# A change to a kernel

A Trainium2 kernel in raw Bass. Each change is traced through the code before it is run; then its result is given, and at the end why.

## The inputs

From the reference program:

~~~python
D_MODEL = 1024
BATCH = 1
SEQ = 256
DEPTH = 1
DEC_BATCH = 1
DEC_SEQ = 1024
PAST_LEN = 256
GRID_W = 64
HEAD_DIM = 64
D_A = 512
H_A = D_A // HEAD_DIM
D_B = 512
H_B = D_B // HEAD_DIM
R_DECAY = 64
R_ICLR = 64
R_GATE = 128
WIN_ROWS = 8
WIN_COLS = 16
D_FF = 2816
N_MOD = 6
D_IN = 3 * D_A + R_DECAY + R_ICLR + R_GATE + 3 * D_B + 2 * D_MODEL
EPS = 1e-6
GN_EPS = 64e-5
DECAY_SCALE = 0.606531
NEG_INF = -1e30
Q_BLOCK = 128
ATTN_SCALE = HEAD_DIM ** -0.5
kernel_name = "hybrid_rwkv7_natten_prefix_denoise_step"
_drawn_inputs = setup_inputs
def setup_inputs(seed: int = 0) -> dict:
    key = jax.random.key(seed)
    ks = jax.random.split(key, 31)
    nrm = lambda i, shape, scale=1.0: scale * jax.random.normal(ks[i], shape, jnp.float32)
    conv_center = jnp.array([0.0, 1.0, 0.0], jnp.float32)[None, :, None]
    return {
        'x_prompt': nrm(0, (BATCH, SEQ, D_MODEL)),
        'x_sample': nrm(1, (DEC_BATCH, DEC_SEQ, D_MODEL)),
        'c': nrm(2, (DEC_BATCH, D_MODEL)),
        'cache_k': nrm(3, (DEC_BATCH, DEPTH, H_B, PAST_LEN, HEAD_DIM)),
        'cache_v': nrm(4, (DEC_BATCH, DEPTH, H_B, PAST_LEN, HEAD_DIM)),
        'state_rwkv': nrm(5, (DEC_BATCH, DEPTH, 2, H_A, HEAD_DIM, HEAD_DIM), 0.5),
        'c_ctx': nrm(6, (D_MODEL,)),
        'norm1_g': 1.0 + nrm(7, (DEPTH, D_MODEL), 0.02),
        'norm2_g': 1.0 + nrm(8, (DEPTH, D_MODEL), 0.02),
        'w_ada': nrm(9, (DEPTH, D_MODEL, N_MOD * D_MODEL), 0.5 * D_MODEL ** -0.5),
        'b_ada': nrm(10, (DEPTH, N_MOD * D_MODEL), 0.01),
        'w_in': nrm(11, (DEPTH, D_MODEL, D_IN), D_MODEL ** -0.5),
        'conv_rkv': conv_center + nrm(12, (DEPTH, 3, 3 * D_A), 0.3),
        'decay_w0': nrm(13, (DEPTH, 2, D_A), 0.5),
        'decay_up': nrm(14, (DEPTH, 2, R_DECAY, D_A), 0.5 * R_DECAY ** -0.5),
        'iclr_a0': nrm(15, (DEPTH, 2, D_A), 0.5),
        'iclr_up': nrm(16, (DEPTH, 2, R_ICLR, D_A), 0.5 * R_ICLR ** -0.5),
        'gate_up': nrm(17, (DEPTH, R_GATE, D_A), R_GATE ** -0.5),
        'k_k': 0.85 + nrm(18, (DEPTH, D_A), 0.1),
        'k_a': 1.0 + nrm(19, (DEPTH, D_A), 0.1),
        'r_k': nrm(20, (DEPTH, H_A, HEAD_DIM), 0.5),
        'gn_w': 1.0 + nrm(21, (DEPTH, D_A), 0.02),
        'gn_b': nrm(22, (DEPTH, D_A), 0.01),
        'rel_bias': nrm(23, (DEPTH, H_B, 2 * WIN_ROWS - 1, 2 * WIN_COLS - 1), 0.5),
        'w_out_a': nrm(24, (DEPTH, D_A, D_MODEL), D_A ** -0.5),
        'w_out_b': nrm(25, (DEPTH, D_B, D_MODEL), D_B ** -0.5),
        'w_out': nrm(26, (DEPTH, D_MODEL, D_MODEL), D_MODEL ** -0.5),
        'w_ffn_up': nrm(27, (DEPTH, D_MODEL, 2 * D_FF), D_MODEL ** -0.5),
        'conv_ffn': conv_center + nrm(28, (DEPTH, 3, D_FF), 0.3),
        'w_ffn_down': nrm(29, (DEPTH, D_FF, D_MODEL), D_FF ** -0.5),
        'norm_f_g': 1.0 + nrm(30, (D_MODEL,), 0.02),
    }
def setup_inputs(seed=0):
    import zlib
    import numpy as np
    out = dict(_drawn_inputs(seed))
    spreads = {}
    factors = {'cache_k': 52.024,
     'cache_v': 43.92,
     'state_rwkv': 8.0,
     'norm2_g': 8.0,
     'k_k': 11.069,
     'gn_w': 33.308,
     'gn_b': 63.964,
     'rel_bias': 58.749,
     'norm_f_g': 2.749}
    for name, (base, spread) in spreads.items():
        noise = np.random.default_rng([zlib.crc32(name.encode()), seed]).standard_normal(out[name].shape)
        drawn = base * np.exp(spread * noise) if base else spread * noise
        out[name] = __import__('jax').numpy.asarray(drawn.astype(out[name].dtype))
    for name, factor in factors.items():
        out[name] = (out[name] * factor).astype(out[name].dtype)
    return out
~~~

## The kernel

This version passes the check below. Parts that the changes do not touch are left out, as marked.

~~~python
import concourse.bass as bass
from concourse import mybir
from concourse.alu_op_type import AluOpType as ALU
from contextlib import ExitStack, contextmanager
import numpy as np
F32 = mybir.dt.float32
F32R = mybir.dt.float32r
ACT = mybir.ActivationFunctionType
AX = mybir.AxisListType
P = 128
D = 1024
KB = D // P
CTX, LAT = 256, 1024
T = CTX + LAT
TB = T // P
HD = 64
NP = 4
# ... lines 18 to 22 left out
NDR = 2 * WIN_R - 1
NDC = 2 * WIN_C - 1
# ... lines 25 to 28 left out
C = 64
NC_CTX, NC = CTX // C, T // C
HB = C // 2
SEGS = [(0, 256), (256, 512), (768, 512)]
B_Q, B_K, B_V, B_GA, B_GB = 14, 18, 22, 26, 34
# ... lines 34 to 47 left out
        at, n = CONSTS[name]
# ... lines 49 to 60 left out
    before = [s < t, s > t]
# ... lines 62 to 75 left out
class Steps:
    def __init__(self, eng, sem):
        self.eng, self.sem, self.base, self.n = eng, sem, 0, 0
    def step(self, ins):
        ins.then_inc(self.sem, 1)
        self.n += 1
# ... lines 82 to 88 left out
        before = self.n
# ... lines 90 to 96 left out
def build(nc, dram):
    ctx = ExitStack()
    with ctx:
        def sem(name):
            return ctx.enter_context(nc.semaphore(name))
        WORDS = 53200
        MEMORY_AT = -(-nc.sbuf_base // 32) * 32
        placed = []
        PS = ctx.enter_context(nc.psum_tensor("PS", [P, 8, 512], F32))
# ... lines 106 to 115 left out
        class Space:
            def __init__(self, at):
                self.at = at
            def __call__(self, *dims, dtype=F32):
                v = view(self.at, *dims, dtype=dtype)
                self.at += int(np.prod(dims))
                return v
# ... lines 123 to 143 left out
        gram_mask = const("gram", NP, 2, 64)
        gram_far = const("gram_far", NP, 2, 64)
        near = const("near", 2, HB)
        eye = const("eye")
# ... lines 148 to 153 left out
        RING = WORDS - 6 * KB * P
# ... lines 155 to 163 left out
        LO_AT = AFTER_YB + 12 * T
        h_full = view(LO_AT, KB, T)
        hL = view(LO_AT, KB, T, dtype=F32R)
        UPPER = LO_AT + KB * T
# ... lines 168 to 235 left out
        def unit_keys(u):
# ... lines 237 to 239 left out
            src = [(vtok, 2 + r0 // 2 + b) for b in range(4)] if r0 % 2 == 0 else \
# ... lines 241 to 244 left out
        rkv = s3(12, T)
# ... lines 246 to 257 left out
        NX = 4 * NP
# ... lines 259 to 272 left out
        E = g3(2, NX, C)
        PX2 = g3(NX, C)
        MS = PX2
        KS = g3(NX, C)
        Bp = g3(NX, C)
        assert g3.at == LO_AT, (g3.at, LO_AT)
        g3 = Space(UPPER + T)
# ... lines 280 to 285 stand in the diff
        Bt, Kt = wk(2 * NP, C), wk(2 * NP, C)
        Vt = wk(2 * NP, C)
        Q = wk(2 * NP, C)
        FY = wk(2 * 2, NP, C)
# ... lines 290 to 301 stand in the diff
        A_, R_, B_, K_ = range(4)
        wk = Space(RING)
        SI = wk(2 * NP, C)
        S0 = wk(2 * NP, C)
        NUNIT = 2 * NC
        yb_kept = sem("yb_kept")
        w_in = [sem(f"w_in{s}") for s in range(2)]
        w_split, w_used = sem("w_split"), sem("w_used")
        TILES = [12] + list(range(4, 8)) + list(range(4)) + list(range(8, 12)) + [13] + list(range(B_GA, B_GA + 2 * KB))
        CONVS, XG, GATES = range(1, 13), 13, range(14, 30)
# ... lines 312 to 318 stand in the diff
        inv_back, inv_in = sem("inv_back"), sem("inv_in")
        kksq_ready, kksum_done, norm_ready, inv_ready, kk_ready = (
            sem(n) for n in ("kksq_ready", "kksum_done", "norm_ready", "inv_ready", "kk_ready"))
        code_done, sig_done, e_ready, exps_done, keys_ready = (
# ... lines 323 to 335 stand in the diff
        var_done, gn_done, gn_out, gate_done, ya_ready = (
            sem(n) for n in ("var_done", "gn_done", "gn_out", "gate_done", "ya_ready"))
        def chunk_at(d, i):
            if d == 0:
                return i * C
            return (NC_CTX - 1 - i) * C if i < NC_CTX else (NC_CTX + NC - 1 - i) * C
# ... lines 342 to 345 left out
        def halves(j, h):
            return slice(64 * h, 64 * h + 64), slice(64 * (h ^ j % 2), 64 * (h ^ j % 2) + 64)
        def two_banks(b, at=0):
            return PS[:, b:b + 2, at:at + NP * C].rearrange("p e (k t) -> p e k t", t=C)
        def by_parity(v):
            return v.rearrange("p (k e) t -> p e k t", e=2)
# ... lines 352 to 387 left out
        WF = WO + KB // 2
        NG = FB // 2
# ... lines 390 to 410 left out
        def _(sp):
# ... lines 412 to 433 left out
            def attention(i):
# ... lines 435 to 443 left out
                for hh in range(2):
                    rb = dram["rel"]
                    win = rb[bass.ds(i * (2 * NDR * NDC) + hh * NDR * NDC, 1)]
                    src = bass.AP(win.tensor, win.offset, [[1, 64], [NDC, NDR], [1, 64]])
# ... lines 448 to 472 left out
            kept = dram["rkv_kept"].rearrange("p (n t) -> p n t", t=T)
            def store_tile(t):
                if t in CONVS:
                    sp.wait_ge(conv_done, t)
                    dst = kept[:, TILES[t], :]
                else:
                    sp.wait_ge(z_out, t + 1)
                    dst = dram["sxg_kept"] if t == XG else dram["gates_kept"][t - GATES[0]]
                sp.dma_start(dst, stage[:, t % 2, :]).then_inc(stage_out[t % 2], 16)
            def load_keys(u):
# ... lines 483 to 486 left out
                for j in range(NP):
                    sp.dma_start(KS.rearrange("p (c j) t -> p j c t", j=NP)[:, j],
                                 kept[:, 4 + j, at:at + 4 * C].rearrange("p (c t) -> p c t", t=C)).then_inc(ks_in, 16)
            def load_reads(u):
# ... lines 491 to 494 left out
                for c in range(4):
                    sp.dma_start(RS[c // 2][:, c % 2 * NP:(c % 2 + 1) * NP, :], kept[:, 0:4, at + c * C:at + (c + 1) * C]).then_inc(rs_in, 16)
            def store_operands(u):
                _, d, at = window(u)
                sp.wait_ge(keys_ready, u + 1)
                for n, src in ((A_, E[:, 0]), (R_, E[:, 1]), (B_, Bp), (K_, SG[:, 0])):
                    sp.dma_start(dram["ops_kept"][d, :, at // C:at // C + 4, n * NP * C:(n + 1) * NP * C],
                                 src.rearrange("p (c j) t -> p c (j t)", j=NP)).then_inc(ops_out, 16)
            def store_blocks(u):
                b, d, _ = window(u)
                sp.wait_ge(ms_copied, u + 1)
                for q in range(4):
                    at = d * 64 + q * NX
                    sp.dma_start(dram["blocks_kept"][b, at:at + NX, :].rearrange("x (s t) -> s x t", t=HB),
                                 MS[HB * q:HB * q + HB, :, HB * (q % 2):HB * (q % 2) + HB]).then_inc(m_out, 16)
# ... lines 510 to 516 stand in the diff
                for d in range(2):
                    at = window(2 * b + d)[2] // C * NP * HB
# ... lines 519 to 527 stand in the diff
                    sp.wait_ge(gk_done, i)
                sp.wait_ge(ops_out, 128 * (i // 4 + 1))
                for d in range(2):
                    sp.dma_start(FX[:, 2 * d:2 * d + 2].rearrange("p a j t -> p (a j t)"),
                                 dram["ops_kept"][d, :, chunk_at(d, i) // C, 0:2 * NP * C]).then_inc(fx_in, 16)
            def load_keys_b(i):
                if i >= 1:
                    sp.wait_ge(bk_done, i)
                for d in range(2):
                    sp.dma_start(FBK[:, 2 * d:2 * d + 2].rearrange("p a j t -> p (a j t)"),
                                 dram["ops_kept"][d, :, chunk_at(d, i) // C, 2 * NP * C:4 * NP * C]).then_inc(fbk_in, 16)
            def load_values(i):
                if i >= 1:
                    sp.wait_ge(vt_done, i)
# ... lines 542 to 559 stand in the diff
                    if u >= 1:
                        store_operands(u - 1)
                    if u < NG_UNITS:
                        load_keys(u)
                if t - 1 in UNIT_SLOT:
                    load_reads((t - 1 - UNIT_SLOT[0]) // 2)
                if t + 3 < len(TILES):
                    load_tile((t + 3) % 2, w_in_block(TILES[t + 3]), t + 2)
                if t >= 2:
# ... lines 569 to 578 stand in the diff
                    load_grams(0)
                    load_keys_b(0)
                    load_values(0)
                if t == 29:
                    sp.wait_ge(w_split, len(TILES) - 1)
                    sp.dma_start(SI, dram["state"].rearrange("d j p k -> p (d j) k")).then_inc(state_in, 16)
            def load_mix(n, q):
                if n >= 1:
# ... lines 587 to 608 stand in the diff
            sp.wait_ge(rh_out, NC)
            sp.wait_ge(s_ready, NC)
            sp.dma_start(sxg, dram["sxg_kept"]).then_inc(gate_in, 16)
            sp.wait_ge(st_read, 2)
# ... lines 613 to 666 left out
        def _(pe):
            mm = pe.matmul
# ... lines 669 to 786 left out
            def products(b, lhs, rhs):
                for j in range(2 * NP):
                    ins = by_head(j, bank(b)[:, j, :], lhs[:, j, :], rhs[:, j, :])
                return ins
# ... lines 791 to 808 left out
            def near_gram(u):
                d = u % 2
                out = PS[:, 6:8, :].rearrange("p e (x t) -> p e x t", t=C)
                lhs, rhs = (Bp, E[:, 0]) if d == 0 else (E[:, 0], Bp)
# ... lines 813 to 883 left out
            Y_BANK, STATE_BANK, RHS_BANK, TURN_BANK = 0, 6, 2, 4
            def at_bank(b, j):
                return two_banks(b)[:, j % 2, j // 2, :]
            def outputs_of_state():
                for j in ODD + EVEN:
                    for h in range(2):
                        f, _ = halves(j, h)
                        ins = mm(at_bank(Y_BANK, j)[f], S[f, j, :], FY[f, 2 * (j // NP) + 1, j % NP, :], start=j < 2, stop=False,
# ... lines 892 to 906 stand in the diff
                    for j in range(2 * NP):
                        for h in range(2):
# ... lines 909 to 914 stand in the diff
                    for h in range(2):
                        f, t = halves(j, h)
                        ins = mm(at_bank(RHS_BANK, j)[t], FY[f, 2 * (j // NP), j % NP, :], S[f, j, :], start=j < 2, stop=False,
                                 skip_group_check=True)
                return ins
            def rhs_of_values(group):
                for j in group:
                    for h in range(2):
                        _, t = halves(j, h)
                        ins = mm(at_bank(RHS_BANK, j)[t], GK[t, 0, j, :], Vt[t, j, :], start=False, stop=True, skip_group_check=True)
                return ins
            def hold(*waits):
# ... lines 927 to 933 stand in the diff
                hold((fx_in, loads), (fbk_in, loads))
                gram(0, 2).then_inc(gb_done, 1)
                if not first:
                    hold((u_out, i), (ys_done, i))
                    outputs_of_tokens().then_inc(y_done, 1)
                    state_update().then_inc(st_done, 1)
                    hold((vt_out, i))
                gram(1, 4).then_inc(gk_done, 1)
                if not first:
# ... lines 943 to 954 stand in the diff
                rhs_of_values(EVEN)
                hold((rh_begun, after))
                rhs_of_values(ODD).then_inc(rh_done, 1)
                hold((bk_out, after))
                outputs_of_state().then_inc(ys_done, 1)
            pe.wait_ge(z_out, len(TILES))
# ... lines 961 to 976 stand in the diff
            pe.wait_ge(u_out, NC)
            pe.wait_ge(ys_done, NC)
# ... lines 979 to 981 left out
            pe.wait_ge(s_ready, NC)
            pe.wait_ge(rh_out, NC)
            for j in range(NP):
                if j >= 1:
                    pe.wait_ge(yc_ready, 3 * j)
                for g, (t0, n) in enumerate(SEGS):
                    mm(PS[:, g, 0:n], same, ya[:, j, t0:t0 + n], start=True, stop=True).then_inc(mean_done, 1)
# ... lines 989 to 991 left out
                for g, (t0, n) in enumerate(SEGS):
                    mm(PS[:, 3 + g, 0:n], same, kTr[:, j, t0:t0 + n], start=True, stop=True).then_inc(mean_done, 1)
# ... lines 994 to 1017 left out
            def first(n):
# ... lines 1019 to 1106 left out
            def ffn_down(i, slots):
                tile, _ = down_at(i)
                last = isinstance(i, int) and i == NG
# ... lines 1110 to 1154 left out
        def _(act):
# ... lines 1156 to 1178 left out
            def attention(i):
                for g, (t0, n) in enumerate(SEGS):
                    act.wait_ge(proj_done, i * PROJ + 1 + g + 1)
                    src = PS[:, g, 0:n].rearrange("p (u t) -> p u t", t=64)
                    dst = qbd[:, t0 // 64:(t0 + n) // 64, :]
# ... lines 1184 to 1335 left out
            def flat(v):
                return v.rearrange("p j n -> p (j n)")
            def act_u(n):
                act.wait_ge(u_done, n + 1)
                act.activation(flat(U), PS[:, 6, :], ACT.Copy).then_inc(u_out, 1)
            def keep_grams(i):
                act.wait_ge(fx_in, 32 * (i + 1))
                if i >= 1:
                    act.wait_ge(ys_done, i)
                act.activation(FY, FX, ACT.Copy).then_inc(fy_ready, 1)
            def act_pair(i):
# ... lines 1347 to 1349 left out
                if i == 0:
                    act.wait_ge(st_turned, 1)
                    act.activation(flat(S0), PS[:, 6, :], ACT.Copy).then_inc(st_read, 1)
                act.wait_ge(bk_done, i + 1)
                if i >= 1:
                    act.wait_ge(st_done, i)
                A.step(act.activation(by_parity(Bt), two_banks(0), ACT.Copy))
                act.activation(by_parity(Kt), two_banks(0, NP * C), ACT.Copy).then_inc(bk_out, 1)
# ... lines 1358 to 1364 stand in the diff
            for i in range(NC):
                act_pair(i)
            act_u(NC - 1)
            act.wait_ge(st_turned, 2)
            act.activation(flat(SI), PS[:, 6, :], ACT.Copy).then_inc(st_read, 1)
# ... lines 1370 to 1375 left out
            for g, (t0, n) in enumerate(SEGS):
                act.wait_ge(inv_back, g + 1)
                act.activation(norm8b[0:8, t0:t0 + n], PS[0:8, g, 0:n], ACT.Copy).then_inc(inv_in, 1)
            def first(n):
                return isinstance(n, int) and n == 0
            for k in range(KB):
                act.wait_ge(mix_ready, k + 1)
                act.activation(mixH[:, k, :], mix[:, k, :], ACT.Copy).then_inc(mix_rounded, 1)
# ... lines 1384 to 1396 left out
            def ffn_values(i, odd, slot):
                f = i * 2 + odd
                _, used = up_at(i, odd)
                act.wait_ge(w_used, used + 1)
                if not first(i):
                    act.wait_ge(uconv_ready, f - 1)
                for g, (t0, m) in enumerate(SEGS):
                    at = t0 + (1 if g == 0 else 2)
                    ins = act.activation(upad[:, odd, at:at + m], PS[:, g, 0:m], ACT.Copy)
                    if g < 2:
                        A.step(ins)
                    else:
                        ins.then_inc(u_copied, 1)
                act.wait_ge(uconv_ready, f + 1)
# ... lines 1411 to 1417 stand in the diff
                for i, even_slot in ((j * 2 + 1, 2), (j * 2 + 2, 1)):
                    ffn_values(i, 0, even_slot)
# ... lines 1420 to 1432 left out
        def _(dve):
            V = Steps(dve, dve_steps)
            stt, tt, ts = dve.scalar_tensor_tensor, dve.tensor_tensor, dve.tensor_scalar
# ... lines 1436 to 1438 left out
            tt(silu, cond_sig, cond_raw, ALU.mult).then_inc(cond_ready, 1)
# ... lines 1440 to 1477 left out
            def attention(i):
# ... lines 1479 to 1499 left out
                for t in range(NU + 3):
# ... lines 1501 to 1524 left out
                    if t >= 3:
                        u = t - 3
                        dve.wait_ge(o_done, i * NU + u + 2)
                        for h in range(2):
                            dst = ybT[:, bass.ds(i, 1), u * 64:(u + 1) * 64].rearrange("p a t -> p (a t)")
# ... lines 1530 to 1561 left out
            def flat(v):
                return v.rearrange("p j n -> p (j n)")
# ... lines 1564 to 1579 left out
            def unit_keys(u):
# ... lines 1581 to 1596 left out
                for n in range(2):
                    part = E[:, 1, n * NX // 2:(n + 1) * NX // 2, :]
                    ins = tt(part, RS[n], part, ALU.mult)
                    if n == 0:
                        V.step(ins)
                    else:
                        ins.then_inc(keys_ready, 1)
# ... lines 1604 to 1610 stand in the diff
                for p in rows:
                    n = HB - p
                    tmp = X_TMP[:, 0:p * n].rearrange("p (s t) -> p s t", t=n)
                    V.link(tt(tmp, M32[:, 0:p, p:p + 1].to_broadcast([P, p, n]), X32[:, p:p + 1, p:HB].to_broadcast([P, p, n]), ALU.mult))
                    V.link(tt(X32[:, 0:p, p:HB], X32[:, 0:p, p:HB], tmp, ALU.add))
            def end_solve():
                dve.tensor_copy(M32, X32.rearrange("p s t -> p t s")).then_inc(solve_done, 1)
            ROWS_BACK = list(range(HB - 1, 0, -1))
            dve.wait_ge(yb_kept, 16)
            V.link(ts(ka_rest, par("k_a"), -1.0, 1.0, ALU.mult, ALU.add))
            for t in range(1, len(TILES) + 1):
# ... lines 1622 to 1625 left out
                if t - 1 in UNIT_SLOT:
                    if t - 1 == UNIT_SLOT[0]:
                        dve.wait_ge(cleared, 3)
                    unit_sums((t - 1 - UNIT_SLOT[0]) // 2)
                if t - 1 in CONVS:
# ... lines 1631 to 1637 stand in the diff
                    if t == SOLVE_SLOT[b][1]:
                        solve(ROWS_BACK[15:])
                        end_solve()
# ... lines 1641 to 1654 stand in the diff
                    at = chunk_at(d, n)
                    yc = by_parity(ya[:, :, at:at + C])
                    tt(yc, yc, two_banks(0)[:, :, 2 * d:2 * d + 2, :], ALU.add).then_inc(y_out, 1)
            def dve_state(n):
# ... lines 1659 to 1661 left out
                last = S if n != NC_CTX - 1 else S_KEPT
                ends = [PEND[:, 2 * (n // 4) + d, (n % 4 if d == 0 else 3 - n % 4) * NP:(n % 4 if d == 0 else 3 - n % 4) * NP + NP] for d in range(2)]
                for d in range(2):
# ... lines 1665 to 1667 left out
                    else:
                        ins.then_inc(s_ready, 1)
                if last is S_KEPT:
                    V.settle()
                    dve.wait_ge(st_read, 1)
# ... lines 1673 to 1702 stand in the diff
                    dve.wait_ge(mean_done, 6 * j + g + 1)
                    stt(ya[:, j, t0:t0 + n], PS[:, g, 0:n], -1.0 / HD, ya[:, j, t0:t0 + n], ALU.mult, ALU.add) \
                        .then_inc(yc_ready, 1)
                for g, (t0, n) in enumerate(SEGS):
                    dve.wait_ge(mean_done, 6 * j + g + 4)
                    tt(vT[:, j, t0:t0 + n], PS[:, 3 + g, 0:n], vT[:, j, t0:t0 + n], ALU.mult).then_inc(bonus_out, 1)
# ... lines 1709 to 1713 left out
            for j in range(NP):
# ... lines 1715 to 1720 left out
                for g, (t0, n) in enumerate(SEGS):
                    dve.wait_ge(gate_done, 3 * j + g + 1)
                    tt(ya[:, j, t0:t0 + n], ya[:, j, t0:t0 + n], PS[:, 3 + g, 0:n], ALU.mult).then_inc(ya_ready, 1)
# ... lines 1724 to 1777 left out
            def ffn_values(i, odd, slot):
# ... lines 1779 to 1791 left out
                dve.wait_ge(w_used, used + 2)
# ... lines 1793 to 1798 left out
            def ffn_adds(i):
                _, used = down_at(i)
                for n in range(KB):
                    dve.wait_ge(w_used, used + (n + 1))
                    if n == 0 and not (isinstance(i, int) and i == 1):
                        dve.wait_ge(down_out, (i - 1) * KB)
                    for g, (t0, m) in enumerate(SEGS):
# ... lines 1806 to 1808 left out
                        if g < 2:
                            V.step(ins)
                        else:
                            ins.then_inc(down_out, 1)
            def ffn_turn(i, even_slot):
# ... lines 1814 to 1820 stand in the diff
            ffn_turn(2, 1)
            with V.loop(1, (NG - 1) // 2, 52) as j:
                ffn_turn(j * 2 + 1, 2)
# ... lines 1824 to 1827 left out
            for b in range(TB):
# ... lines 1829 to 1833 left out
                stt(y_tok[:, b % 4, :], banks, tstat[:, 1, b:b + 1], gain_f, ALU.mult, ALU.mult).then_inc(y_ready, 1)
        @block.gpsimd
        def _(pool):
            G = Steps(pool, pool_steps)
# ... lines 1838 to 1846 left out
            def split_tile(s, loads, used, src=None):
                src = raw[s] if src is None else src
                pool.wait_ge(w_in[0 if src is raw[0] else 1], loads * 16)
                if used is not None:
                    pool.wait_ge(w_used, used)
                G.link(pool.tensor_tensor(hi[s], src, ones_tile, ALU.mult))
                pool.tensor_tensor(lo[s], src, hi[s], ALU.subtract).then_inc(w_split, 1)
# ... lines 1854 to 1857 left out
            pool.memset(zpad[:, :, :], 0.0).then_inc(cleared, 1)
            pool.memset(RESET, 1.0).then_inc(cleared, 1)
            pool.wait_ge(cleared, 2)
            pool.memset(RESET.rearrange("p (j t) -> p j t", t=C)[:, :, 0:1], 0.0).then_inc(cleared, 1)
# ... lines 1862 to 1872 stand in the diff
            for n in range(KB):
                m = n + 2
# ... lines 1875 to 1880 left out
                else:
                    pool.wait_ge(x1sq_added, n)
                    pool.tensor_tensor(x1sq_sum, x1sq_sum, x1sq, ALU.add).then_inc(x1sq_added, 1)
            pool.wait_ge(ms_done, 1)
            pool.memset(upad[:, :, :], 0.0).then_inc(cleared, 1)
            def split_up(i, odd):
                _, used = up_at(i, odd)
                turn = WF + 1 + odd if isinstance(i, int) and i == 0 else i * 3 + (WF + 2 * odd)
# ... lines 1889 to 1896 left out
            def split_down(i, slots=(0, 1)):
                _, used = down_at(i)
                turn = i * 3 + (WF if isinstance(i, int) and i == NG else WF + 1)
# ... lines 1900 to 1919 left out
def kernel(**inputs):
# ... lines 1921 to 1923 left out
    one = {k: a[k][0] for k in ("w_ada", "b_ada", "w_in", "conv_rkv", "decay_w0", "decay_up", "iclr_a0", "iclr_up",
                                "gate_up", "k_k", "k_a", "r_k", "gn_w", "gn_b", "rel_bias", "w_out_a", "w_out_b",
                                "w_out", "w_ffn_up", "conv_ffn", "w_ffn_down", "norm1_g", "norm2_g")}
    def blocks(w):
# ... lines 1928 to 1933 left out
        at, n = PARAMS[name]
# ... lines 1935 to 1947 left out
    ins = {
        "consts": constants(),
        "params": params,
        "x": np.concatenate([a["x_prompt"][0], a["x_sample"][0]]).reshape(TB, P, D),
        "w_ada": one["w_ada"].T.reshape(48, P, D),
        "cond": np.concatenate([a["c_ctx"], a["c"][0]]).reshape(1, 2 * D),
# ... lines 1954 to 1969 left out
    arrays, dram = {}, {}
    for name, v in ins.items():
        arrays[f"in_{name}"] = np.ascontiguousarray(v)
        dram[name] = nc.dram_tensor(f"in_{name}", v.shape, mybir.dt.from_np(v.dtype), kind="ExternalInput").ap()
    for name, shape in outs.items():
        dram[name] = nc.dram_tensor(f"out_{name}", shape, F32, kind="ExternalOutput").ap()
    dram["start"] = nc.dram_tensor("start", (1, 64), F32).ap()
    dram["sxg_kept"] = nc.dram_tensor("sxg_kept", (P, T), F32).ap()
    dram["rkv_kept"] = nc.dram_tensor("rkv_kept", (P, 12 * T), F32).ap()
    dram["gates_kept"] = nc.dram_tensor("gates_kept", (2 * KB, P, T), F32).ap()
    dram["ops_kept"] = nc.dram_tensor("ops_kept", (2, P, NC, 4 * NP * C), F32).ap()
    dram["blocks_kept"] = nc.dram_tensor("blocks_kept", (NC // 4, P, HB * HB), F32).ap()
    dram["solved_kept"] = nc.dram_tensor("solved_kept", (2, P, 2, NC * NP * HB), F32).ap()
    dram["yb_kept"] = nc.dram_tensor("yb_kept", (P, NP * T), F32).ap()
# ... lines 1984 to 1990 left out
~~~

## The check

Each version is built for the chip and then run in the instruction-level simulator with its race detector on. The run must end, and the outputs must be finite and agree with the reference within bounds. A version can fail by a data race, a semaphore race, a deadlock, NaN or inf, wrong values, a read of memory that it has not written, or a refusal by the build. The simulator fills memory that was never written with NaN and refuses most reads of bytes that still belong to an earlier tile. The race detector takes semaphore waits and drains, with what follows from them, as order. Queue order serves between TensorE's matmuls and transposes, except in the row-tile case below; on another engine it does not order a compute instruction's write after an earlier compute instruction's read, whatever the distance. It also counts as data races, when nothing orders them, two engines on one PSUM bank and 32-partition quadrant, reads included; two matmuls from different row tiles of one tiling mode into one bank and quadrant; and two Pool instructions in which different Q7 cores both read or both write the same 16 partitions, the cores being counted from each operand's start partition. A wait on an engine's compute instruction covers its earlier compute instructions. Most reads of SBUF or PSUM bytes last written under another tensor's name are refused, padding included.

## Change 1, to the kernel above

~~~diff
--- before.py
+++ after.py
@@ -280,6 +280,11 @@
         codes = g3(2, NP * P)
         RESET = g3(NX * C // 2)
         assert g3.at + NX * C // 2 <= RING
+        wk = Space(UPPER + T)
+        S = wk(2 * NP, C)
+        solved = [wk(2, 2 * NP, HB)]
+        DX = wk(2, 2 * NP, C)
+        assert wk.at <= RING
         wk = Space(FREE)
         GB = wk(2, 2 * NP, C)
         GK = wk(2, 2 * NP, C)
@@ -290,12 +295,9 @@
         Z = wk(2 * NP, C)
         RH, U = wk(2 * NP, C), wk(2 * NP, C)
         S_KEPT = wk(2 * NP, C)
+        solved_1 = wk(2, 2 * NP, HB)
         assert wk.at <= FREE + KB * T, wk.at
-        wk = Space(UPPER + T)
-        S = wk(2 * NP, C)
-        wk.at += 2 * NP * C
-        DX = wk(2, 2 * NP, C)
-        assert wk.at <= RING
+        solved.append(solved_1)
         wk = Space(FREE + KB * T)
         FX, FBK, FV = wk(2 * 2, NP, C), wk(2 * 2, NP, C), wk(2 * NP, C)
         assert wk.at <= FREE + KB * T + 2 * ZP
@@ -312,7 +314,8 @@
         NG_UNITS = 2 * NC // 4
         UNIT_SLOT = [9 + 2 * u for u in range(NG_UNITS)]
         NBATCH = NC // 4
-        SOLVE_SLOT = [(15 + 4 * b, 17 + 4 * b) for b in range(NBATCH - 1)]
+        SOLVE_SLOT = [(15 + 4 * b, 17 + 4 * b) for b in range(NBATCH - 2)]
+        SOLVE_FROM, SOLVED_BY = (0, 8), (7, 15)
         gate_in, state_in, cleared = sem("gate_in"), sem("state_in"), sem("cleared")
         w_round, z_out, conv_done = sem("w_round"), sem("z_out"), sem("conv_done")
         stage_out = [sem(f"stage_out{s}") for s in range(2)]
@@ -323,13 +326,14 @@
             sem(n) for n in ("code_done", "sig_done", "e_ready", "exps_done", "keys_ready"))
         ks_in, rs_in, ops_out, near_done, ms_copied, m_out, m_in, solve_done, solved_out = (
             sem(n) for n in ("ks_in", "rs_in", "ops_out", "near_done", "ms_copied", "m_out", "m_in", "solve_done", "solved_out"))
-        fx_in, fbk_in, fv_in, dx_in, fy_ready = (sem(n) for n in ("fx_in", "fbk_in", "fv_in", "dx_in", "fy_ready"))
+        fx_in, fbk_in, fv_in, solved_in, fy_ready = (sem(n) for n in ("fx_in", "fbk_in", "fv_in", "solved_in", "fy_ready"))
         gb_done, gk_done, far_out, gb_out, gk_out = (sem(n) for n in ("gb_done", "gk_done", "far_out", "gb_out", "gk_out"))
         vt_done, vt_out, bk_done, bk_out = (sem(n) for n in ("vt_done", "vt_out", "bk_done", "bk_out"))
         lz_done, lz_ready, q_done, q_out = (sem(n) for n in ("lz_done", "lz_ready", "q_done", "q_out"))
         rh_done, rh_out, u_done, u_out, y_done, y_out, st_done, s_ready = (
             sem(n) for n in ("rh_done", "rh_out", "u_done", "u_out", "y_done", "y_out", "st_done", "s_ready"))
         st_turned, st_read, fin_stored = (sem(n) for n in ("st_turned", "st_read", "fin_stored"))
+        dx_ready = sem("dx_ready")
         rh_begun, ys_done = sem("rh_begun"), sem("ys_done")
         bonus_ready, mean_done, yc_ready, bonus_out, ysq_ready = (
             sem(n) for n in ("bonus_ready", "mean_done", "yc_ready", "bonus_out", "ysq_ready"))
@@ -510,7 +514,7 @@
             def load_blocks(b):
                 sp.wait_ge(m_out, 2 * 64 * (b + 1))
                 if b >= 1:
-                    sp.wait_ge(solved_out, 256 * b)
+                    sp.wait_ge(solved_out, 512 * b)
                 sp.dma_start(M32.rearrange("p s t -> p (s t)"), dram["blocks_kept"][b]).then_inc(m_in, 16)
             def store_solved(b):
                 sp.wait_ge(solve_done, b + 1)
@@ -519,9 +523,10 @@
                     for kind in range(2):
                         src = X32 if kind == d else M32
                         for q in range(4):
-                            dst = dram["solved_kept"][d, HB * q:HB * q + HB, kind, at:at + NX * HB]
-                            sp.dma_start(dst.rearrange("s (x t) -> x s t", t=HB), src[d * 64 + q * NX:d * 64 + (q + 1) * NX]) \
-                                .then_inc(solved_out, 16)
+                            for e in range(2):
+                                row = HB * (q if kind == 1 or e == 0 else q ^ 2)
+                                dst = dram["solved_kept"][d, row:row + HB, kind, at:at + NX * HB].rearrange("s (x e t) -> e x s t", e=2, t=HB)
+                                sp.dma_start(dst[e], src[d * 64 + q * NX + e:d * 64 + (q + 1) * NX:2]).then_inc(solved_out, 16)
             def load_grams(i):
                 if i >= 1:
                     sp.wait_ge(fy_ready, i)
@@ -542,18 +547,17 @@
                 for d in range(2):
                     sp.dma_start(FV[:, d * NP:(d + 1) * NP, :], kept[:, 8:12, chunk_at(d, i):chunk_at(d, i) + C]).then_inc(fv_in, 16)
             def load_solved(i):
-                if i >= 1:
-                    sp.wait_ge(q_done, i)
+                if i == 0:
+                    sp.wait_ge(code_done, 2 * NG_UNITS)
+                elif i == 1:
+                    sp.wait_ge(w_used, len(TILES))
                 else:
-                    sp.wait_ge(cleared, 4)
-                sp.wait_ge(solved_out, 256 * (i // 4 + 1))
+                    sp.wait_ge(dx_ready, i - 1)
+                sp.wait_ge(solved_out, 512 * (i // 4 + 1))
                 for d in range(2):
-                    n = chunk_at(d, i) // C
-                    for q in range(4):
-                        dst = DX[HB * q:HB * q + HB, :, d * NP:(d + 1) * NP, HB * (q % 2):HB * (q % 2) + HB]
-                        for kind in range(2):
-                            sp.dma_start(dst[:, kind], dram["solved_kept"][d, HB * q:HB * q + HB, kind, n * NP * HB:(n + 1) * NP * HB]
-                                         .rearrange("s (j t) -> s j t", t=HB)).then_inc(dx_in, 16)
+                    n = chunk_at(d, i) // C * NP * HB
+                    sp.dma_start(solved[i % 2][:, :, d * NP:(d + 1) * NP, :].rearrange("p k j t -> p k (j t)"),
+                                 dram["solved_kept"][d, :, :, n:n + NP * HB]).then_inc(solved_in, 16)
             for t in range(len(TILES) + 1):
                 if t in UNIT_SLOT or t == UNIT_SLOT[-1] + 2:
                     u = (t - UNIT_SLOT[0]) // 2
@@ -569,10 +573,12 @@
                     store_tile(t - 1)
                 if t - 2 in UNIT_SLOT:
                     store_blocks((t - 2 - UNIT_SLOT[0]) // 2)
-                for b in range(NBATCH - 1):
+                for b in range(NBATCH - 2):
                     if t == SOLVE_SLOT[b][1] + 1:
                         store_solved(b)
-                if t - 3 in UNIT_SLOT and (t - 3 - UNIT_SLOT[0]) // 2 % 2 == 1:
+                if t == 30:
+                    load_solved(0)
+                if t - 3 in UNIT_SLOT and t < 30 and (t - 3 - UNIT_SLOT[0]) // 2 % 2 == 1:
                     load_blocks((t - 3 - UNIT_SLOT[0]) // 4)
                 if t == 24:
                     sp.wait_ge(conv_done, 12)
@@ -587,22 +593,22 @@
                     sp.wait_ge(mix_mm, 2 * n - 1 + q)
                 sp.dma_start(raw[q][:, 0:NP, :].rearrange("p k n -> p (k n)"),
                              dram[("w_oa", "w_ob")[q]][n]).then_inc(w_in[q], 16)
-            load_solved(0)
             for i in range(1, NC):
+                load_solved(i)
                 load_grams(i)
                 load_keys_b(i)
                 load_values(i)
-                load_solved(i)
                 if i == 1:
                     sp.wait_ge(stage_out[0], 14 * 16)
                     sp.wait_ge(stage_out[1], 15 * 16)
                     sp.wait_ge(w_split, len(TILES))
                     load_mix(0, 1)
-                if i in (3, 5, 7):
-                    n = (i - 3) // 2
-                    sp.dma_start(rkv[:, 4 * n:4 * n + 4, :], kept[:, 4 * n:4 * n + 4, :]).then_inc(state_in, 16)
-                if i == 9:
-                    store_solved(NBATCH - 1)
+                if 2 <= i < 14:
+                    sp.dma_start(rkv[:, i - 2, :], kept[:, i - 2, :]).then_inc(state_in, 16)
+                if i in SOLVED_BY:
+                    store_solved(NBATCH - 2 + SOLVED_BY.index(i))
+                    if i == SOLVED_BY[0]:
+                        load_blocks(NBATCH - 1)
             sp.wait_ge(w_used, len(TILES))
             sp.dma_start(gate_w, dram["gate_up"]).then_inc(gate_in, 16)
             sp.wait_ge(y_out, NUNIT)
@@ -892,15 +898,16 @@
                                  skip_group_check=True)
                 return ins
             def outputs_of_tokens():
-                def one(j):
-                    for lhs, rhs in ((U[:, j, :], GB[:, 1, j, :]), (Vt[:, j, :], GK[:, 1, j, :])):
-                        for h in range(2):
-                            f, t = halves(j, h)
-                            ins = mm(at_bank(Y_BANK, j)[f], lhs[t], rhs[t], start=False, stop=True, skip_group_check=True)
+                def one(j, n):
+                    lhs, rhs = ((U[:, j, :], GB[:, 1, j, :]), (Vt[:, j, :], GK[:, 1, j, :]))[n]
+                    for h in range(2):
+                        f, t = halves(j, h)
+                        ins = mm(at_bank(Y_BANK, j)[f], lhs[t], rhs[t], start=False, stop=True, skip_group_check=True)
                     return ins
                 for j, k in zip(ODD, EVEN):
-                    one(k)
-                    ins = one(j)
+                    for n in range(2):
+                        one(k, n)
+                        ins = one(j, n)
                 return ins
             def state_update():
                 for lhs, rhs, first in ((Bt, U, True), (Kt, Vt, False)):
@@ -909,6 +916,18 @@
                             f, t = halves(j, h)
                             ins = mm(at_bank(STATE_BANK, j)[f], lhs[t, j, :], rhs[t, j, :], start=first and j < 2, stop=not first,
                                      skip_group_check=True)
+                return ins
+            def joined():
+                for j in range(2 * NP):
+                    for h in range(2):
+                        f, t = halves(j, h)
+                        ins = mm(at_bank(STATE_BANK, j)[f], GB[t, 0, j, :], DX[t, 1, j, :], start=True, stop=True)
+                return ins
+            def inverse():
+                for j in range(2 * NP):
+                    for h in range(2):
+                        f, t = halves(j, h)
+                        ins = mm(at_bank(STATE_BANK, j)[t], Z[f, j, :], DX[f, 0, j, :], start=True, stop=True)
                 return ins
             def rhs_of_state():
                 for j in range(2 * NP):
@@ -927,7 +946,7 @@
                 pe.wait_ge(consts_in, 48)
                 for sem, value in waits:
                     pe.wait_ge(sem, value)
-            def turn(i, after, twice, loads, blocks, first=False):
+            def turn(i, after, twice, loads, first=False):
                 if not first:
                     hold((rh_out, i), (q_out, i))
                     products(6, Q, RH).then_inc(u_done, 1)
@@ -943,12 +962,12 @@
                     hold((y_out, twice), (fy_ready, i))
                 to_tokens(Y_BANK, 0, lambda j: FBK[:, 2 * (j // NP), j % NP, :])
                 to_tokens(Y_BANK, NP * C, lambda j: FBK[:, 2 * (j // NP) + 1, j % NP, :]).then_inc(bk_done, 1)
-                hold((far_out, after), (s_ready, after), (dx_in, blocks))
-                products(7, GB[:, 0], DX[:, 1]).then_inc(lz_done, 1)
+                hold((far_out, after), (s_ready, after), (dx_ready, after))
+                joined().then_inc(lz_done, 1)
                 hold((gk_out, after), (fv_in, loads))
                 to_tokens(TURN_BANK, 0, lambda j: FV[:, j, :]).then_inc(vt_done, 1)
                 hold((lz_ready, after))
-                products(7, Z, DX[:, 0]).then_inc(q_done, 1)
+                inverse().then_inc(q_done, 1)
                 hold((gb_out, after), (fy_ready, after))
                 rhs_of_state().then_inc(rh_begun, 1)
                 hold((vt_out, after))
@@ -961,16 +980,15 @@
             pe.wait_ge(ms_copied, NG_UNITS)
             pe.wait_ge(state_in, 32)
             state_turned(6, lambda j: SI[:, j, :]).then_inc(st_turned, 1)
-            turn(0, 1, 0, 32, 256, first=True)
+            turn(0, 1, 0, 32, first=True)
             pe.wait_ge(st_read, 1)
             with ExitStack() as counts:
-                after, twice, loads, blocks = (counts.enter_context(pe.register(n)) for n in ("after", "twice", "loads", "blocks"))
+                after, twice, loads = (counts.enter_context(pe.register(n)) for n in ("after", "twice", "loads"))
                 with pe.Fori(1, NC) as i:
                     pe.reg_add(after, i, 1)
                     pe.reg_add(twice, i, i)
                     pe.reg_mul(loads, after, 32)
-                    pe.reg_mul(blocks, after, 256)
-                    turn(i, after, twice, loads, blocks)
+                    turn(i, after, twice, loads)
             pe.wait_ge(rh_out, NC)
             pe.wait_ge(q_out, NC)
             products(6, Q, RH).then_inc(u_done, 1)
@@ -1358,7 +1376,7 @@
                 act.wait_ge(vt_done, i + 1)
                 act.activation(by_parity(Vt), two_banks(4), ACT.Copy).then_inc(vt_out, 1)
                 act.wait_ge(q_done, i + 1)
-                act.activation(flat(Q), PS[:, 7, :], ACT.Copy).then_inc(q_out, 1)
+                act.activation(by_parity(Q), two_banks(6), ACT.Copy).then_inc(q_out, 1)
                 act.wait_ge(rh_done, i + 1)
                 act.activation(by_parity(RH), two_banks(2), ACT.Copy).then_inc(rh_out, 1)
             act.wait_ge(w_used, len(TILES))
@@ -1411,7 +1429,7 @@
                 act.activation(uconv[odd][:, 0:T], uconv[odd][:, 0:T], ACT.Gelu_apprx_tanh).then_inc(gelu_ready, 1)
                 act.wait_ge(fact_ready, f + 1)
                 act.activation(factH[:, slot, :], fact[:, slot, :], ACT.Copy).then_inc(fact_rounded, 1)
-            act.wait_ge(cleared, 6)
+            act.wait_ge(cleared, 5)
             ffn_values(0, 0, 1)
             ffn_values(0, 1, 0)
             with A.loop(0, (NG - 1) // 2, 8) as j:
@@ -1604,7 +1622,7 @@
             def begin_solve(b):
                 dve.wait_ge(m_in, 16 * (b + 1))
                 if b >= 1:
-                    dve.wait_ge(solved_out, 256 * b)
+                    dve.wait_ge(solved_out, 512 * b)
                 V.link(dve.memset(X32, 0.0))
                 V.link(dve.memset(X32.rearrange("p s t -> p (s t)")[:, 0:HB * HB:HB + 1], 1.0))
             def solve(rows):
@@ -1631,7 +1649,7 @@
                     conv(t - 1)
                 if t - 1 in UNIT_SLOT:
                     unit_keys((t - 1 - UNIT_SLOT[0]) // 2)
-                for b in range(NBATCH - 1):
+                for b in range(NBATCH - 2):
                     if t == SOLVE_SLOT[b][0]:
                         begin_solve(b)
                         solve(ROWS_BACK[0:15])
@@ -1641,14 +1659,22 @@
             dve.wait_ge(code_done, 2 * NG_UNITS)
             dve.memset(S, 0.0).then_inc(s_ready, 1)
             dve.wait_ge(s_ready, 1)
-            def mask_gram(b, dst, mask, a, last):
+            def mask_one(b, dst, mask, a, done):
                 for e in range(2):
                     ins = tt(dst[:, a, e:2 * NP:2, :], PS[:, b + e, :].rearrange("p (k a t) -> p k a t", a=2, t=C)[:, :, a, :],
                              mask[:, :, a, :], ALU.mult)
-                    if e == 0 or last is None:
+                    if e == 0:
                         V.step(ins)
                     else:
-                        ins.then_inc(last, 1)
+                        ins.then_inc(done, 1)
+            def mask_both(b, dst, mask, done):
+                for e in range(2):
+                    ins = tt(dst[:, :, e:2 * NP:2, :].rearrange("p a k t -> p k a t"),
+                             PS[:, b + e, :].rearrange("p (k a t) -> p k a t", a=2, t=C), mask, ALU.mult)
+                    if e == 0:
+                        V.step(ins)
+                    else:
+                        ins.then_inc(done, 1)
             def dve_y(n):
                 dve.wait_ge(y_done, n + 1)
                 for d in range(2):
@@ -1673,30 +1699,30 @@
                     dve.tensor_copy(S, S0).then_inc(s_ready, 1)
             def dve_pair(i):
                 dve.wait_ge(gb_done, i + 1)
-                mask_gram(2, GB, gram_far, 0, far_out)
+                mask_one(2, GB, gram_far, 0, far_out)
                 if i >= 1:
                     dve_y(i - 1)
                     dve_state(i - 1)
-                mask_gram(2, GB, gram_far, 1, gb_out)
                 dve.wait_ge(gk_done, i + 1)
-                mask_gram(4, GK, gram_mask, 0, None)
-                mask_gram(4, GK, gram_mask, 1, gk_out)
+                mask_both(4, GK, gram_mask, gk_out)
                 dve.wait_ge(lz_done, i + 1)
-                tt(Z, PS[:, 7, :].rearrange("p (j t) -> p j t", t=C), eye.unsqueeze(1).to_broadcast([P, 2 * NP, C]),
-                   ALU.add).then_inc(lz_ready, 1)
+                tt(by_parity(Z), two_banks(6), eye.unsqueeze(1).unsqueeze(1).to_broadcast([P, 2, NP, C]), ALU.add).then_inc(lz_ready, 1)
+                mask_one(2, GB, gram_far, 1, gb_out)
                 dve.wait_ge(s_ready, i + 1)
-            dve.wait_ge(cleared, 5)
+            dve.wait_ge(cleared, 4)
             for i in range(NC):
                 dve_pair(i)
-                if i < 8:
-                    if i == 0:
-                        begin_solve(NBATCH - 1)
-                    solve(ROWS_BACK[4 * i:4 * i + 4])
-                    if i == 7:
-                        end_solve()
+                for n in range(2):
+                    at = 5 * (i - SOLVE_FROM[n])
+                    if 0 <= at < HB:
+                        if at == 0:
+                            begin_solve(NBATCH - 2 + n)
+                        solve(ROWS_BACK[at:at + 5])
+                        if at + 5 >= HB - 1:
+                            end_solve()
             dve_y(NC - 1)
             dve.wait_ge(y_out, NUNIT)
-            dve.wait_ge(state_in, 80)
+            dve.wait_ge(state_in, 32 + 12 * 16)
             for j in range(NP):
                 stt(kTr[:, j, :], kTr[:, j, :], par("r_k", j), rT[:, j, :], ALU.mult, ALU.mult).then_inc(bonus_ready, 1)
                 for g, (t0, n) in enumerate(SEGS):
@@ -1814,7 +1840,7 @@
                 ffn_values(i, 0, even_slot)
                 ffn_adds(i)
                 ffn_values(i, 1, 0)
-            dve.wait_ge(cleared, 6)
+            dve.wait_ge(cleared, 5)
             ffn_values(0, 0, 1)
             ffn_values(0, 1, 0)
             ffn_turn(1, 2)
@@ -1862,11 +1888,24 @@
             for t in range(2, len(TILES)):
                 pool.wait_ge(w_round, t - 1)
                 pool.tensor_tensor(lo[t % 2], raw[t % 2], hi[t % 2], ALU.subtract).then_inc(w_split, 1)
+            def expand(i):
+                pool.wait_ge(solved_in, 32 * (i + 1))
+                if i >= 1:
+                    pool.wait_ge(q_done, i)
+                for kind in (1, 0):
+                    ins = pool.tensor_tensor(DX[:, kind].rearrange("p j (b t) -> p j b t", t=HB),
+                                             solved[i % 2][:, kind].unsqueeze(2).to_broadcast([P, 2 * NP, 2, HB]),
+                                             near.unsqueeze(1).to_broadcast([P, 2 * NP, 2, HB]), ALU.mult)
+                    if kind == 1:
+                        G.step(ins)
+                    else:
+                        ins.then_inc(dx_ready, 1)
             pool.wait_ge(keys_ready, NG_UNITS)
-            pool.wait_ge(code_done, 2 * NG_UNITS)
-            pool.memset(DX, 0.0).then_inc(cleared, 1)
+            expand(0)
             pool.wait_ge(w_used, len(TILES))
             pool.memset(ya[:, :, :], 0.0).then_inc(cleared, 1)
+            for i in range(1, NC):
+                expand(i)
             pool.wait_ge(gate_done, 3 * NP)
             for n in range(2):
                 split_tile(n, WO + 1, WO_TILE + n - 1)
~~~

### Trace

1. Hunks in order.
- Layout: `S`, `solved[0]` (512 words) and `DX` sit at UPPER+T; `solved_1` (512 words) joins the FREE space.
- `SOLVE_SLOT` covers batches 0 to 2; batches 3 and 4 are solved inside the scan (`SOLVE_FROM`, `SOLVED_BY`).
- `dx_in` becomes `solved_in`; `dx_ready` is new.
- `solved_out` counts 512 per batch. `store_solved` splits by parity `e` and swaps halves for kind 0, odd heads.
- `load_solved` fills alternating compact buffers. The SP loops are reordered, and `rkv` loads one tile per trip.
- PE: `outputs_of_tokens` is reordered; `joined` and `inverse` use banks 6 and 7; `turn` loses `blocks`.
- ACT reads Q from banks 6 and 7. `cleared` totals drop by one.
- DVE: new mask helpers, Z from banks 6 and 7, solves of five rows.
- Pool: `expand` builds DX; the DX memset goes.

2. Space. The old code skipped `2 * NP * C` = 512 words before DX. `solved[0]` is 2*8*32 = 512 words, so DX stays put. FREE holds GB 1024, GK 1024, Bt+Kt 1024, Vt 512, Q 512, FY 1024, Z 512, RH+U 1024, S_KEPT 512 and solved_1 512. That is 7680 words against `KB * T` = 10240, so it fits.

3. Are the solve counts right? `NBATCH` is 5. `at` runs 0, 5, ..., 30 over seven trips, and `at + 5 >= 31` holds only at 30. `end_solve` therefore falls at i=6 and i=14, before `SOLVED_BY` 7 and 15. One `store_solved` has 2*2*4*2 = 32 DMAs, or 512 increments, matching every wait.
- Blocks 0 to 3 load at t = 14, 18, 22 and 26; `store_solved(2)` comes earlier in the t=26 trip.
- `load_blocks(4)` follows `store_solved(3)` at i=7, ahead of `begin_solve(4)` at i=8.
- `load_solved(12)` needs 2048, issued at i=7; `load_solved(16)` needs 2560, issued at i=15. No cycle appears.

4. Does moving `load_blocks(4)` expose MS to the `rkv` loads? It carried `m_out` ≥ 640 at t=30. MS is PX2, 3072 to 2048 words below LO_AT. If `rkv` ends at LO_AT (its base is left out), that is tiles 9 and 10, loaded at i=11 and 12, after the i=7 wait. The remaining owners of that area are in omitted lines.

5. `cleared`: three early increments, ya gives 4, upad gives 5. The visible waits are 3, 4, 5 and 5, which agree. `expand(0)` lost the direct `code_done` wait, but `load_solved(0)` waits for `code_done` 20 and Pool waits for `solved_in`, so that order survives.

6. DX reuse: `expand(i)` waits for `q_done` i, and the inverse is the last reader of DX in turn i-1. PE waits for `dx_ready` i+1. The single increment sits on kind 0, after kind 1 on the same engine, so it covers both. Kind 0 for odd heads is stored at `q ^ 2`, matching `DX[f, 0]` where `joined` uses `DX[t, 1]`. The content of `near` is left out.

7. Row tiles: in `joined`, even j writes bank 6 with row half equal to column half; odd j writes bank 7 with them crossed. `inverse` keeps that pairing, as does `state_update`. Each bank half has one row tile, so there is no PE conflict here.

8. Can one `solved_in` count serve two buffers in flight? A load is two DMAs of 16, so 32. Pool's `expand(i)` does `pool.wait_ge(solved_in, 32 * (i + 1))`.
- Load 0 is issued at t=30.
- Load 1 comes at scan trip 1 behind `sp.wait_ge(w_used, len(TILES))` and `solved_out` 512. Neither depends on load 0 landing or on Pool's wait.
- SP therefore issues load 1 with load 0 possibly in flight, and both raise `solved_in`. Pool's wait for 32 can be met by a mixture.

9. Does something later restore order? Load 2 waits for `dx_ready` 1, which is `expand(0)`. Among SP's other waits there, `fy_ready` 1, `gk_done` 1, `bk_done` 1 and `vt_done` 1 belong to turn 0 and do not need load 1. Load 2's increments can therefore help meet Pool's 64 for load 1. At a middle trip, load 10 waits for `dx_ready` 9, which is `expand(8)`; load 9 is unconfirmed while `expand(9)` waits for 320. At the last trip, load 19 waits for `dx_ready` 18, which proves load 17 only; Pool's 608 for load 18 is exposed.

10. Would the common SP queue order them? The Trainium skill's DMA page ("Bandwidth & Descriptors") says completion is not FIFO per issuing engine. It also says two DMAs in flight sharing one semaphore let a later one's early engine increments fill an earlier count, and asks for one semaphore per in-flight slot. Other double-buffered streams here do so: `w_in[q]` and `stage_out[t % 2]`. `fx_in`, `fbk_in` and `fv_in` are reloaded only after their consumer has passed its wait. The suspicion stands as a semaphore race.

11. PSUM bank 6 at the start. `state_turned(6, ...)` fills it; ACT later runs `act.activation(flat(S0), PS[:, 6, :], ...)` and raises `st_read`. PE's `pe.wait_ge(st_read, 1)` stands after `turn(0, ...)`. Inside turn 0, before `joined`, the waits are `consts_in`, `fx_in`, `fbk_in`, `far_out` 1, `s_ready` 1 and `dx_ready` 1. The `fy_ready` hold is under `if not first`. None comes from ACT's read of S0. `joined` writes bank 6 with `start=True`, where the old products used bank 7. That is a PSUM data race as well.

12. Later turns: `products(6, Q, RH)` holds `q_out` i, `state_update` holds `u_out`, and `joined` holds `s_ready`. Bank 6 is guarded there. Z is written after `lz_done` and `inverse` holds `lz_ready`. `mask_one` of GB half 1 now follows Z, while PE's next use holds `gb_out`.

13. Ranking. Both faults lie on every schedule of the printed code. `joined` needs `dx_ready` 1, so it comes after `expand(0)` has passed its `solved_in` 32. The increments of load 1 are issued without order against that same wait, and w_used 30 is due near the moment load 0 goes out. The semaphore fault is therefore expected to be met first, with the bank 6 race as the near alternative. The forecast is a semaphore race on `solved_in`.

Verdict before the run: it fails with a semaphore race (chance of passing: 4 in 100).

### Result

The version failed with a semaphore race.

~~~text
SemaphoreRace: Pool (I-13038) waits for semaphore $186 solved_in >= 32, which can be met by SP (I-763) (incremented it to 16), SP (I-764) (incremented it to 32) and also by SP (I-767) (incremented it to 48), SP (I-768) (incremented it to 64): on hardware the wait may pass after either.
~~~

## Trying a fix

Steps 8 to 10 found it: Pool's `solved_in` >= 32, meant for load 0 (SP I-763, I-764), can be met by load 1 (I-767, I-768). Each buffer needs its own count. Step 11's bank 6 race needs `st_read` before the first `joined()`.

~~~diff
--- before.py
+++ after.py
@@ -327,5 +327,6 @@
         ks_in, rs_in, ops_out, near_done, ms_copied, m_out, m_in, solve_done, solved_out = (
             sem(n) for n in ("ks_in", "rs_in", "ops_out", "near_done", "ms_copied", "m_out", "m_in", "solve_done", "solved_out"))
-        fx_in, fbk_in, fv_in, solved_in, fy_ready = (sem(n) for n in ("fx_in", "fbk_in", "fv_in", "solved_in", "fy_ready"))
+        fx_in, fbk_in, fv_in, fy_ready = (sem(n) for n in ("fx_in", "fbk_in", "fv_in", "fy_ready"))
+        solved_in = [sem(f"solved_in{s}") for s in range(2)]
         gb_done, gk_done, far_out, gb_out, gk_out = (sem(n) for n in ("gb_done", "gk_done", "far_out", "gb_out", "gk_out"))
         vt_done, vt_out, bk_done, bk_out = (sem(n) for n in ("vt_done", "vt_out", "bk_done", "bk_out"))
@@ -558,5 +559,5 @@
                     n = chunk_at(d, i) // C * NP * HB
                     sp.dma_start(solved[i % 2][:, :, d * NP:(d + 1) * NP, :].rearrange("p k j t -> p k (j t)"),
-                                 dram["solved_kept"][d, :, :, n:n + NP * HB]).then_inc(solved_in, 16)
+                                 dram["solved_kept"][d, :, :, n:n + NP * HB]).then_inc(solved_in[i % 2], 16)
             for t in range(len(TILES) + 1):
                 if t in UNIT_SLOT or t == UNIT_SLOT[-1] + 2:
@@ -964,4 +965,6 @@
                 to_tokens(Y_BANK, NP * C, lambda j: FBK[:, 2 * (j // NP) + 1, j % NP, :]).then_inc(bk_done, 1)
                 hold((far_out, after), (s_ready, after), (dx_ready, after))
+                if first:
+                    hold((st_read, 1))
                 joined().then_inc(lz_done, 1)
                 hold((gk_out, after), (fv_in, loads))
@@ -1890,5 +1893,5 @@
                 pool.tensor_tensor(lo[t % 2], raw[t % 2], hi[t % 2], ALU.subtract).then_inc(w_split, 1)
             def expand(i):
-                pool.wait_ge(solved_in, 32 * (i + 1))
+                pool.wait_ge(solved_in[i % 2], 32 * (i // 2 + 1))
                 if i >= 1:
                     pool.wait_ge(q_done, i)
~~~

Load `i` waits for `dx_ready` at `i - 1`, so `expand(i - 2)` has passed its wait before the same semaphore rises again; ten loads per buffer end at 320. ACT raises `st_read` before it waits for `bk_done`, and PE has raised that before the new hold, so no cycle is seen. The `rkv` loads, one tile per trip, and the contents of `near` rest on left-out lines and remain the main risk. Chance of passing: 77 in 100.

The patched version passed the check.

The run confirms that the two faults are gone from the patched version, which was not run on a chip. The patch cures the count fault: one semaphore per buffer, and loads 0 and 1 may still overlap. It gives up one semaphore more. The bank 6 wait was not tested alone; it delays the first `joined` until ACT has copied `S0`, and leaves `pe.wait_ge(st_read, 1)` after `turn(0, ...)` redundant.

## Why change 1 failed

The rule is the one in the Trainium skill's DMA page that step 10 cites. An increment that a wait did not count is safe once it is ordered after that wait, as `dx_ready` orders the second load of a buffer, or after the increments that the wait counted. Load 1 was ordered after neither Pool's wait for 32 nor load 0's increments. Before the change, the `q_done` wait before each reload followed PE's `dx_in` wait.

For bank 6, the check's rule asks for order between two engines on one PSUM bank and quadrant; the old products used bank 7 there.

A chip can be harmed: `expand` may read a partly landed buffer; that page reports stale partitions seen in another program whose DMAs in flight shared one semaphore.

The trace in hindsight. The trace's forecast was right. Steps 8 to 10 decided it. Step 5's list of visible waits on `cleared` leaves out Pool's own `pool.wait_ge(cleared, 2)`, which the change does not affect. Step 11's second fault, `joined` overwriting bank 6 before ACT copies it to `S0`, is ordered away in the patched version by the `st_read` hold; its failure was not run. The passing run closes, for the checker, the doubts of step 4 about `rkv` over left-out owners and of step 6 about the unprinted `near`.

To carry over. When a single-buffered DMA load becomes double-buffered but keeps one semaphore, check that each load is issued only after the previous one's full count is known to have arrived, or that each slot has its own semaphore and its next load is ordered after the wait for its earlier one or after that load's full count. When a product moves to another PSUM bank, check the first trip for a reader of that bank whose wait stands later.
